# A modulated transformer block with two attentions and product-key expert lookup

A Trainium2 kernel in raw Bass, and a series of changes to it. Each change is traced through the code, then its result is given.

The kernel is written with explicit semaphores, one instruction stream per engine. Weights are split chunk by chunk: ScalarE copies a high part (`z_high`), the Vector engine or GpSimd subtracts it in place to leave the low part (`W_INL` lies on `W_IN`), and the Tensor engine sums products of parts for each of the 34 entries of `TILES` into PSUM bank n % 4. Beside the tile loop the Vector engine runs `ada`, one `MOD` column at a time, on weights that the sync queue streams through `BESIDE` and `RING`. Attention over 16 units, the output projection and the expert lookup follow, and reuse the space of the finished weights. Counting semaphores such as `s_tile`, `s_zh`, `s_zl`, `s_zlp`, `s_ada` and `s_sq` order all of this.

## The inputs

The reference program's inputs, by name, type and shape:

~~~text
x: float32 [1, 256, 1024]
c: float32 [1, 1024]
positions: int32 [1, 256]
w_ada: float32 [1, 1024, 6144]
b_ada: float32 [1, 6144]
g_mix: float32 [1, 1024]
w_in: float32 [1, 1024, 2592]
g_qa: float32 [1, 768]
w_uq: float32 [1, 768, 768]
g_kva: float32 [1, 256]
w_ukv: float32 [1, 256, 1024]
rel_bias: float32 [32, 8]
w_out: float32 [1, 1024, 1024]
g_ffn: float32 [1, 1024]
w_pq: float32 [1, 1024, 1024]
peer_keys: float32 [1, 8, 2, 128, 64]
peer_u: float32 [1, 16384, 1024]
peer_v: float32 [1, 16384, 1024]
g_final: float32 [1024]
~~~

## The kernel

This version passes the check below. Parts that the changes do not touch are left out, as marked.

~~~python
from contextlib import ExitStack
import numpy as np
import concourse.bass as bass
from concourse import mybir
F32 = mybir.dt.float32
F32R = mybir.dt.float32r
BF16 = mybir.dt.bfloat16
I32 = mybir.dt.int32
U32 = mybir.dt.uint32
ALU = mybir.AluOpType
ACT = mybir.ActivationFunctionType
AX = mybir.AxisListType
P = 128
T = 256
TT = T // P
D = 1024
KD = D // P
EPS = 1e-6
Q_LORA, KV_LORA = 768, 256
CQ, CKV = Q_LORA // P, KV_LORA // P
HEADS = 8
NOPE, ROPE, HDIM = 64, 32, 64
MLA_SCALE = float((NOPE + ROPE) ** -0.5)
MOBA_SCALE = float(HDIM ** -0.5)
PAIRS = HEADS // 2
NKEYS = 128
PH = 8
TOPK = 16
GT = 8
GROUPS = T // GT
ACT_ROWS = 6
LAST_U = 28
BLOCKS = NKEYS
LOWEST = -3.0e38
MASKED = -1.0e30
THETA = 10000.0
SH_A, SC_A, GT_A, SH_F, SC_F, GT_F = (KD * i for i in range(6))
ADA = 6 * KD
ADA_FIRST = 2 * KD
ADA_BESIDE = 2 * KD
ADA_RING = ADA - ADA_BESIDE
V_B, V_GMIX, V_GQA, V_GKVA, V_GFFN = 0, 48, 56, 62, 64
V_INV, V_SGN, V_EPS = 72, 73, 74
NVEC = 76
TWO_PI = 2.0 * np.pi
C1 = 6.28125
C2 = float(np.float32(TWO_PI - C1).view(np.int32) & ~0xFFF)
C2 = float((np.float32(TWO_PI - C1).view(np.int32) & np.int32(~0xFFF)).view(np.float32))
C3 = float(np.float32(TWO_PI - C1 - C2))
ROUND = 12582912.0
PI_IN = 3.1415925
HALF_PI = float(np.float32(np.pi / 2))
TILES = ([("cq", i) for i in range(CQ)] + [("ckv", i) for i in range(CKV)] + [("kr", 0), ("kr", 1)]
         + [("mq", i) for i in range(PAIRS)] + [("mk", i) for i in range(PAIRS)]
         + [("mv", i) for i in range(TT)]
         + [("qn", i) for i in range(PAIRS)] + [("qr", i) for i in range(4)]
         + [("kn", i) for i in range(PAIRS)] + [("v", i) for i in range(TT)])
Z_TILES = TILES.index(("qn", 0))
Z_CHUNKS, UQ_CHUNKS = 22, 8
CHUNKS = Z_CHUNKS + UQ_CHUNKS + 2
POOL_LOWS = [c for c in range(CHUNKS) if c % 2 == 1]
def last_chunk(n):
    kind, i = TILES[n]
    if kind == "mv":
        return Z_CHUNKS - 1
    if kind in ("qn", "qr"):
        return Z_CHUNKS + i + (PAIRS if kind == "qr" else 0)
    if kind in ("kn", "v"):
        return CHUNKS - 2 + (kind == "v")
    return n
DVE_READS = ("cq", "ckv", "kr", "qr")
ACT_READS = ("mq", "mk", "mv", "qn", "kn", "v")
def tile_no(kind, i=0):
    return TILES.index((kind, i))
def dve_reads(n):
    return sum(kind in DVE_READS for kind, _ in TILES[:n + 1])
def act_reads(n):
    return sum(kind in ACT_READS for kind, _ in TILES[:n + 1])
def build(nc, consts, vecs, c_row, positions, xT, w_ada, w_in, w_uq, w_ukv, rel, w_out, w_pq, keys, u_tab, v_tab,
          g_final, out):
    base = (nc.sbuf_base + 63) // 64 * 64
    def place(name, at, shape, dt=F32):
        return nc.alloc_sbuf_tensor_at(name, shape, dt, offset=base + 4 * at)
    AG = place("AG", 0, [P, BLOCKS, T])
    W_IN = place("W_IN", 0, [P, 22, KD, P])
    W_UQ = place("W_UQ", 22528, [P, 8, CQ, P])
    W_UKV = place("W_UKV", 28672, [P, 2, D])
    W_INL = place("W_INL", 0, [P, Z_CHUNKS, D], F32R)
    W_UQL = place("W_UQL", 22528, [P, UQ_CHUNKS, CQ * P], F32R)
    W_UKVL = place("W_UKVL", 28672, [P, 2, D], F32R)
    WUH = place("WUH", 4608, [P, 2, CQ * P], F32R)
    SILU = place("SILU", 30720, [P, D])
    BT = place("BT", 22528, [P, HEADS, T])
    QN = place("QN", 0, [P, HEADS, T])
    QR = place("QR", 2048, [P, HEADS, T])
    OT = place("OT", 4096, [P, KD, T])
    OTL = place("OTL", 4096, [P, KD, T], F32R)
    RT = place("RT", 4096, [P, 2, T])
    W_OP = place("W_OP", 6144, [P, KD + PH, D])
    W_OPL = place("W_OPL", 6144, [P, KD + PH, D], F32R)
    W_OPH = place("W_OPH", 28672, [P, 2, D], F32R)
    KEYS = place("KEYS", 24576, [P, PH, 2 * NKEYS])
    SC = place("SC", 28672, [P, TT * PH, 2, NKEYS])
    TI = place("TI", 24576, [P, TT * PH, 2, TOPK])
    BEST = place("BEST", 25088, [P, TT * PH, TOPK])
    POS = place("POS", 25344, [P, TT * PH, TOPK], U32)
    WK = place("WK", 25600, [P, 2, 2, NKEYS])
    CAND = place("CAND", 26112, [P, 2, TOPK, TOPK])
    TV = place("TV", 26624, [P, 2, 2, TOPK])
    TIU = place("TIU", 26688, [P, 2, 2, TOPK], U32)
    BV = place("BV", 26752, [P, 2, TOPK])
    PU = place("PU", 26784, [P, 2, TOPK], U32)
    AIU = place("AIU", 25600, [P, 2, TT * PH, TOPK], U32)
    AIF = place("AIF", 26112, [P, 2, TT * PH, TOPK])
    EQ = place("EQ", 26880, [P, 4, TOPK, TOPK])
    GSUM = place("GSUM", 27904, [P, TT * PH])
    GREC = place("GREC", 27920, [P, TT * PH])
    XT = place("XT", 32768, [P, KD, T])
    HT = place("HT", 34816, [P, KD, T])
    HTL = place("HTL", 34816, [P, KD, T], F32R)
    OTH = place("OTH", 34816, [P, KD, T], F32R)
    OHI = place("OHI", 34816, [P, 2, GT, P])
    DIAG = place("DIAG", 34816, [P, KD, P])
    WH = place("WH", 34816, [P, 2, T], F32R)
    WL = place("WL", 35328, [P, 2, T], F32R)
    QM = place("QM", 36864, [P, HEADS, T])
    H2H = place("H2H", 36864, [P, KD, T], F32R)
    X1 = place("X1", 36864, [P, TT, D])
    ANG = place("ANG", 38912, [P, 3, T])
    KM = place("KM", 38912, [P, PAIRS, T])
    KN = place("KN", 39936, [P, PAIRS, T])
    H2L = place("H2L", 38912, [P, KD, T], F32R)
    GTB = place("GTB", 38912, [P, D])
    GFB = place("GFB", 39936, [P, D])
    VM = place("VM", 40960, [P, TT, 512])
    VN = place("VN", 41984, [P, TT, 512])
    QP = place("QP", 40960, [P, PH, T])
    GTOK = place("GTOK", 40960, [P, TT * PH, TOPK])
    ITOK = place("ITOK", 41216, [P, 2, TT * PH, TOPK])
    RANKED = place("RANKED", 41728, [P, 3, T])
# ... lines 141 to 144 left out
    BESIDE = (place("BESIDE0", 39936, [P, D]), place("BESIDE1", 41984, [P, D]), place("BESIDE2", 31744, [P, D]))
    RING = place("RING", 43008, [P, 4, D])
    HTH = place("HTH", 43008, [P, KD, T], F32R)
    WZH = place("WZH", 45056, [P, 2, D], F32R)
    WVH = place("WVH", 34816, [P, 2, D], F32R)
    CQH = place("CQH", 49152, [P, CQ + CKV, T], F32R)
    CQL = place("CQL", 47104, [P, CQ + CKV, T], F32R)
    CQT = place("CQT", 47104, [P, CQ + CKV, T])
    S = place("S", 47104, [P, 2, 2, T])
    PR = place("PR", 48128, [P, 2, 2, T])
    HI = place("HI", 47104, [P, 2, D], F32R)
    OHJ = place("OHJ", 47104, [P, 2, GT, P])
    AWAY = place("AWAY", 49152, [P, 2, GT, P])
    SQ = place("SQ", 49152, [P, KD, T])
    PT = place("PT", 49152, [P, 2, 2, 2, P])
    LO = place("LO", 49152, [P, 2, D], F32R)
    EPI = place("EPI", 47104, [P, TT, 2, D])
    KR = place("KR", 51200, [P, T])
    COS = place("COS", 51456, [P, T])
    SIN = place("SIN", 51712, [P, T])
    RSTD = place("RSTD", 51968, [P, T])
    CONST = place("CONST", 52224, [P, 512])
    IDENT, IOTA, MASK = CONST[:, 0:128], CONST[:, 128:256], CONST[:, 256:512]
    ONES = place("ONES", 52736, [P, P])
    VEC = place("VEC", 52864, [P, NVEC])
    MOD = place("MOD", 52952, [P, ADA])
    GAIN1 = place("GAIN1", 53000, [P, KD])
    GAIN2 = place("GAIN2", 53008, [P, KD])
    NMAX = place("NMAX", 53040, [P, 2, 2])
    SUM = place("SUM", 53048, [P, 2, 2])
    REC = place("REC", 53056, [P, 2, 2])
    SSQ = place("SSQ", 53064, [P, 3, TT])
    with ExitStack() as ctx:
        PS = ctx.enter_context(nc.psum_tensor("PS", [P, 8, 512], F32))
        def sem(name):
            return ctx.enter_context(nc.semaphore(name))
# ... lines 181 to 211 left out
        S_BANK = (4, 5, 2, 3)
        UNITS = [(g, qt) for g in range(2 * PAIRS) for qt in range(TT)]
        WIN_SPLIT = [0, 1, 2, 4, 6, 8, 10, 12, 14, 16, 18, 20, 22]
        def win_part(c):
            return [c < b for b in WIN_SPLIT[1:]].index(True)
        @block.sync
        def _(sp):
            sp.dma_start(SILU[:], c_row.partition_broadcast(P)).then_inc(s_c, 16)
            def load_ada(c):
                if c >= 4 and c != ADA_FIRST + ADA_BESIDE + c % 4:
                    sp.wait_ge(s_ada, c - 3)
                sp.dma_start(RING[:, c % 4, :], w_ada[c]).then_inc(s_ring[c % 4], 16)
            def load_in(c):
                sp.dma_start(W_IN[:, c].rearrange("p k n -> p (k n)"), w_in[:, c * D:(c + 1) * D])\
                  .then_inc(s_win[win_part(c)], 16)
            for c in range(4):
                load_ada(c)
            sp.dma_start(XT[:], xT).then_inc(s_x, 16)
            sp.dma_start(VEC[:], vecs).then_inc(s_vec, 16)
            sp.dma_start(CONST[:], consts).then_inc(s_const, 16)
            sp.dma_start(ANG[:, 0, :].bitcast(I32), positions.partition_broadcast(P)).then_inc(s_pos, 16)
            for c in range(4, ADA_FIRST):
                load_ada(c)
            def load_beside(c):
                if c >= ADA_FIRST + 3:
                    sp.wait_ge(s_ada, c - 2)
                sp.dma_start(BESIDE[c % 3][:], w_ada[c]).then_inc(s_beside[c % 3], 16)
# ... lines 239 to 252 left out
            for a in range(3):
                load_beside(ADA_FIRST + Z_CHUNKS - 9 + a)
            sp.wait_ge(s_tile, Z_TILES)
            for c in range(ADA_FIRST + ADA_BESIDE, ADA):
                load_ada(c)
            for j in range(4):
                sp.wait_ge(s_ada, ADA - 3 + j)
                sp.dma_start(RING[:, j, :], u_tab[j]).then_inc(s_ring[j], 16)
            with sp.Fori(1, BLOCKS // 4) as i:
# ... lines 262 to 279 left out
        def z_parts(c):
            if c < Z_CHUNKS:
                return W_IN[:, c].rearrange("p k n -> p (k n)"), WZH[:, c % 2, :], W_INL[:, c, :]
            c -= Z_CHUNKS
            if c < UQ_CHUNKS:
                return W_UQ[:, c].rearrange("p k n -> p (k n)"), WUH[:, c % 2, :], W_UQL[:, c, :]
            return W_UKV[:, c - UQ_CHUNKS, :], WVH[:, c % 2, :], W_UKVL[:, c - UQ_CHUNKS, :]
        @block.gpsimd
        def _(pool):
            nc.gpsimd.memset(ONES[:], 1.0).then_inc(s_ones, 1)
            nc.gpsimd.memset(QM[:], 0.0).then_inc(s_zero, 1)
            for c in POOL_LOWS:
                pool.wait_ge(s_zh, c + 1)
                a, h, to = z_parts(c)
                nc.gpsimd.tensor_tensor(to, a, h.bitcast(F32), ALU.subtract).then_inc(s_zlp, 1)
                if c in (17, 19):
                    for k in range(2) if c == 17 else range(2, CQ + CKV):
                        pool.wait_ge(s_lath, k + 1)
                        nc.gpsimd.tensor_tensor(CQL[:, k, :], CQT[:, k, :], CQH[:, k, :].bitcast(F32), ALU.subtract)\
                          .then_inc(s_latl, 1)
                if c == POOL_LOWS[1]:
                    pool.wait_ge(s_tile, 4)
                    nc.gpsimd.memset(QN[:], 0.0).then_inc(s_zeroq, 1)
                    nc.gpsimd.memset(QR[:], 0.0).then_inc(s_zeroq, 1)
            for g in range(2 * PAIRS):
                pool.wait_ge(s_oth, g + 1)
                nc.gpsimd.tensor_tensor(OTL[:, g, :], OT[:, g, :], OTH[:, g, :].bitcast(F32), ALU.subtract)\
                  .then_inc(s_otl, 1)
                if g == 2 * PAIRS - 2:
                    pool.wait_ge(s_wh, 1)
                    nc.gpsimd.tensor_tensor(W_OPL[:, 0, :], W_OP[:, 0, :], W_OPH[:, 0, :].bitcast(F32), ALU.subtract)\
                      .then_inc(s_wlp, 1)
        @block.scalar
        def _(act):
# ... lines 314 to 318 left out
            def root(n, width, bank, to):
                act.wait_ge(s_ssq, n + 1)
                nc.scalar.activation(to[:], PS[:, bank, 0:T], ACT.Sqrt, bias=VEC[:, V_EPS:V_EPS + 1],
                                     scale=1.0 / width).then_inc(s_root, 1)
            act.wait_ge(s_vec, 16)
            root(0, D, 5, RSTD)
            def z_high(c):
# ... lines 326 to 337 left out
                elif c >= 2:
                    act.wait_ge(s_tile, [last_chunk(n) for n in range(len(TILES))].index(c - 2) + 1
                                if c - 2 != Z_CHUNKS - 1 else Z_TILES)
                nc.scalar.copy(to, src).then_inc(s_zh, 1)
            def latent_high(k):
                act.wait_ge(s_lat, k + 1)
                nc.scalar.copy(CQH[:, k, :], CQT[:, k, :]).then_inc(s_lath, 1)
            def load_out(c):
                src, ready = (w_out, s_wout) if c < KD else (w_pq, s_wpq)
                act.dma_start(W_OP[:, c, :], src[:, c % KD].rearrange("p k n -> p (k n)")).then_inc(ready[c % KD // 4], 16)
# ... lines 348 to 354 left out
            for n, (kind, i) in enumerate(TILES):
                bank = n % 4
                for c in range(last_chunk(n - 1) + 3 if n else 2, min(last_chunk(n) + 3, CHUNKS)):
                    z_high(c)
                if kind in ACT_READS:
                    act.wait_ge(s_tile, n + 1)
                if kind in ("cq", "ckv"):
                    act.wait_ge(s_dread, n + 1)
                    nc.scalar.activation(SQ[:, n, :], CQT[:, n, :], ACT.Square).then_inc(s_sq, 1)
                elif kind in ("mq", "qn"):
                    to = QM if kind == "mq" else QN
                    act.wait_ge(s_zero if kind == "mq" else s_zeroq, 1)
                    nc.scalar.copy(to[0:64, 2 * i, :], PS[0:64, bank, 0:T])
                    nc.scalar.copy(to[64:128, 2 * i + 1, :], PS[64:128, bank, 0:T]).then_inc(s_aread, 1)
                elif kind in ("mk", "kn"):
                    nc.scalar.copy((KM if kind == "mk" else KN)[:, i, :], PS[:, bank, 0:T]).then_inc(s_aread, 1)
                elif kind in ACT_READS:
                    nc.scalar.copy((VM if kind == "mv" else VN)[:, i, :], PS[:, bank, :]).then_inc(s_aread, 1)
                if n == tile_no("kn") - 1:
                    act.wait_ge(s_ada, ADA_FIRST + ADA_BESIDE)
                if n == 6:
                    act.wait_ge(s_ang, 1)
                    nc.scalar.activation(SIN[:], ANG[:, 1, :], ACT.Sin).then_inc(s_trig, 1)
                    nc.scalar.activation(COS[:], ANG[:, 2, :], ACT.Sin).then_inc(s_trig, 1)
                if n == 9:
                    act.wait_ge(s_xn, KD)
                    root(1, Q_LORA, 4, RSTD)
                if n == 13:
                    act.wait_ge(s_lat, CQ)
                    root(2, KV_LORA, 5, RSTD)
                if n == len(TILES) - 1:
                    act.dma_start(BT[:], rel).then_inc(s_bias, 16)
                if n == 14:
                    for k in range(CQ):
                        latent_high(k)
                if n == 16:
                    for k in range(CQ, CQ + CKV):
                        latent_high(k)
            def high(c):
                act.wait_ge((s_wout if c < KD else s_wpq)[c % KD // 4], 64)
                if 2 <= c < KD + 2:
                    act.wait_ge(s_y, c - 1)
                elif c >= KD + 2:
                    act.wait_ge(s_q, c - KD - 1)
                nc.scalar.copy(W_OPH[:, c % 2, :], W_OP[:, c, :]).then_inc(s_wh, 1)
            N = len(UNITS)
            for step in range(N + 3):
                if step < N:
                    load_out(step)
                if step == N - 1:
                    act.dma_start(KEYS[:], keys).then_inc(s_keys, 16)
                if step < N:
                    u, b = step, step % 2
                    W = P * (UNITS[u][1] + 1)
                    act.wait_ge(s_nm, u + 1)
                    if u >= 2:
                        act.wait_ge(s_t, u - 1)
                    for j in range(2):
                        ins = nc.scalar.activation(PR[:, b, j, 0:W], S[:, b, j, 0:W], ACT.Exp,
# ... lines 414 to 450 left out
            def u_step(j, at, first=False):
                act.wait_ge(s_ring[j], at * 4 + (ADA_RING * 4 + 16))
                if not first or j >= 2:
                    act.wait_ge(s_umm, at + j - 1)
                nc.scalar.copy(HI[:, j % 2, :], RING[:, j, :]).then_inc(s_uh, 1)
                if not first or j >= 2:
                    nc.scalar.activation(AG[:, bass.ds(at + j - 2, 1), :].rearrange("p o t -> p (o t)"),
                                         PS[:, (j + 2) % 4, 0:T], ACT.Gelu).then_inc(s_gelu, 1)
# ... lines 459 to 476 left out
            def away(j, g):
                for t in range(ACT_ROWS):
                    ins = nc.scalar.activation(AWAY[:, j, t, :], IOTA, ACT.Abs, bias=RANKED[:, 1, bass.ds(g * GT + t, 1)])
                ins.then_inc(s_away, 1)
            def onehot_i(j, g):
                act.wait_ge(s_away, g + 1)
                nc.scalar.activation(OHI[:, j, 0:ACT_ROWS], AWAY[:, j, 0:ACT_ROWS], ACT.Relu, scale=-1.0, bias=1.0)\
                  .then_inc(s_ohi, 1)
# ... lines 485 to 499 left out
            def v_step(j, at, first=False):
                act.wait_ge(s_ring[j], at * 4 + ((ADA_RING + BLOCKS) * 4 + 16))
                if not first or j >= 2:
                    act.wait_ge(s_vmm, at + j - 1)
                if first and j == 0:
                    act.wait_ge(s_gmm, GROUPS)
                nc.scalar.copy(HI[:, j % 2, :], RING[:, j, :]).then_inc(s_vh, 1)
                if first and j == 0:
                    act.wait_ge(s_gated, GROUPS)
                nc.scalar.copy(WH[:, j % 2, :], AG[:, bass.ds(at + j, 1), :].rearrange("p o t -> p (o t)"))\
                  .then_inc(s_vh, 1)
# ... lines 511 to 523 left out
        def _(dve):
            V = nc.vector
            done = [0]
            def step(ins):
                ins.then_inc(s_d, 1)
                done[0] += 1
                dve.wait_ge(s_d, done[0])
            def ada(c):
                if ADA_FIRST <= c < ADA_FIRST + ADA_BESIDE:
                    dve.wait_ge(s_beside[c % 3], 16 * ((c - ADA_FIRST) // 3 + 1))
                    w = BESIDE[c % 3][:]
                else:
                    dve.wait_ge(s_ring[c % 4], 16 * ((c if c < ADA_FIRST else c - ADA_BESIDE) // 4 + 1))
                    w = RING[:, c % 4, :]
                V.tensor_tensor_reduce(w, w, SILU[:], 1.0, 0.0, ALU.mult, ALU.add, MOD[:, c:c + 1]).then_inc(s_ada, 1)
            dve.wait_ge(s_silu, 1)
            for c in range(12):
# ... lines 541 to 543 left out
            for k in range(KD):
                V.tensor_tensor(HT[:, k, :], XT[:, k, :], RSTD[:], ALU.mult).then_inc(s_xn, 1)
            for c in range(12, ADA_FIRST):
                ada(c)
            dve.wait_ge(s_ada, ADA_FIRST)
            step(V.tensor_tensor(MOD[:, 0:ADA_FIRST], MOD[:, 0:ADA_FIRST], VEC[:, V_B:V_B + ADA_FIRST], ALU.add))
            V.scalar_tensor_tensor(out=GAIN1[:], in0=MOD[:, SC_A:SC_A + KD], scalar=1.0,
                                   in1=VEC[:, V_GMIX:V_GMIX + KD], op0=ALU.add, op1=ALU.mult).then_inc(s_gain, 1)
            dve.wait_ge(s_gain, 1)
            dve.wait_ge(s_xn, KD)
            def z_low(c):
                if c not in POOL_LOWS:
                    dve.wait_ge(s_zh, c + 1)
                    a, h, to = z_parts(c)
                    V.tensor_tensor(to, a, h.bitcast(F32), ALU.subtract).then_inc(s_zl, 1)
            for k in range(KD + 1):
                if k < KD:
                    dve.wait_ge(s_hh, k + 1)
                    V.tensor_scalar(HT[:, k, :], HT[:, k, :], GAIN1[:, k:k + 1], MOD[:, SH_A + k:SH_A + k + 1],
                                    ALU.mult, ALU.add).then_inc(s_h, 1)
                if k >= 1:
                    dve.wait_ge(s_h, k)
                    V.tensor_tensor(HTL[:, k - 1, :], HT[:, k - 1, :], HTH[:, k - 1, :].bitcast(F32), ALU.subtract)\
                     .then_inc(s_hl, 1)
            z_low(0)
            z_low(1)
            rotated = [0]
            def rotate(n, i):
                a, b = PS[:, n % 4, 0:T], PS[:, (n + 1) % 4, 0:T]
                dve.wait_ge(s_tile, n + 2)
                dve.wait_ge(s_rope, 1 + rotated[0])
                V.tensor_tensor(RT[:, 0, :], a, COS[:], ALU.mult).then_inc(s_dread, 1)
                V.tensor_tensor(RT[:, 1, :], b, SIN[:], ALU.mult).then_inc(s_dread, 1)
                dve.wait_ge(s_dread, dve_reads(n + 1))
                if i is None:
                    V.tensor_tensor(KR[:], RT[:, 0, :], RT[:, 1, :], ALU.add).then_inc(s_rope, 1)
                else:
                    for h in range(4):
                        r = slice(32 * h, 32 * h + 32)
                        ins = V.tensor_tensor(QR[r, 4 * i + h, :], RT[r, 0, :], RT[r, 1, :], ALU.add)
                    ins.then_inc(s_rope, 1)
                rotated[0] += 1
            def latent(k):
                gain = V_GQA + k if k < CQ else V_GKVA + k - CQ
                V.scalar_tensor_tensor(out=CQT[:, k, :], in0=CQT[:, k, :], scalar=VEC[:, gain:gain + 1], in1=RSTD[:],
                                       op0=ALU.mult, op1=ALU.mult).then_inc(s_lat, 1)
            LATENTS = {11: (0, 1, 2), 12: (3, 4, 5), 14: (6, 7)}
            ADA_NONE = (4, 9, 14, 18, 20, 21)
            made = ADA_FIRST
            for n, (kind, i) in enumerate(TILES):
                if kind in ("cq", "ckv"):
                    dve.wait_ge(s_tile, n + 1)
                    V.tensor_copy(CQT[:, n, :], PS[:, n % 4, 0:T]).then_inc(s_dread, 1)
                for c in range(last_chunk(n - 1) + 3 if n else 2, min(last_chunk(n) + 3, CHUNKS)):
                    z_low(c)
                if n == 4:
                    dve.wait_ge(s_vec, 16)
                    dve.wait_ge(s_pos, 16)
                    step(V.tensor_copy(ANG[:, 1, :], ANG[:, 0, :].bitcast(I32)))
                    step(V.tensor_scalar(ANG[:, 0, :], ANG[:, 1, :], VEC[:, V_INV:V_INV + 1], None, ALU.mult))
                    step(V.tensor_scalar(ANG[:, 1, :], ANG[:, 0, :], 1.0 / TWO_PI, ROUND, ALU.mult, ALU.add))
                    step(V.tensor_scalar(ANG[:, 1, :], ANG[:, 1, :], ROUND, None, ALU.subtract))
                    for c in (C1, C2, C3):
                        step(V.scalar_tensor_tensor(out=ANG[:, 0, :], in0=ANG[:, 1, :], scalar=-c, in1=ANG[:, 0, :],
                                                    op0=ALU.mult, op1=ALU.add))
                    step(V.tensor_scalar(ANG[:, 1, :], ANG[:, 0, :], PI_IN, -PI_IN, ALU.min, ALU.max))
                    step(V.scalar_tensor_tensor(out=ANG[:, 2, :], in0=ANG[:, 1, :], scalar=-1.0, in1=ANG[:, 1, :],
                                                op0=ALU.mult, op1=ALU.max))
                    V.tensor_scalar(ANG[:, 2, :], ANG[:, 2, :], -1.0, HALF_PI, ALU.mult, ALU.add).then_inc(s_ang, 1)
                if (kind, i) == ("kr", 1):
                    dve.wait_ge(s_trig, 2)
                    V.tensor_scalar(SIN[:], SIN[:], VEC[:, V_SGN:V_SGN + 1], None, ALU.mult).then_inc(s_rope, 1)
                    dve.wait_ge(s_rope, 1)
                    dve.wait_ge(s_const, 16)
                    rotate(n - 1, None)
                if kind == "qr" and i % 2 == 1:
                    dve.wait_ge(s_zeroq, 2)
                    rotate(n - 1, i // 2)
                if n == 10:
                    dve.wait_ge(s_root, 2)
                    step(V.reciprocal(RSTD[:], RSTD[:]))
                if n == 14:
                    dve.wait_ge(s_root, 3)
                    step(V.reciprocal(RSTD[:], RSTD[:]))
                for k in LATENTS.get(n, ()):
                    latent(k)
                if n >= 2 and n not in ADA_NONE and made < ADA - KD:
                    ada(made)
                    made += 1
            N = len(UNITS)
            def low_part(c):
                dve.wait_ge(s_wh, c + 1)
                V.tensor_tensor(W_OPL[:, c, :], W_OP[:, c, :], W_OPH[:, c % 2, :].bitcast(F32), ALU.subtract)\
                 .then_inc(s_wl, 1)
            for at in range(N + 1):
                if at < N:
                    u, b = at, at % 2
                    g, qt = UNITS[u]
                    W = P * (qt + 1)
                    dve.wait_ge(s_s, u + 1)
                    if u >= 2:
                        dve.wait_ge(s_p, u - 1)
                    if g == PAIRS and qt == 0:
                        dve.wait_ge(s_bias, 16)
                        V.tensor_tensor(BT[:], BT[:], MASK.unsqueeze(1).broadcast_to([P, HEADS, T]), ALU.add)\
                         .then_inc(s_mask, 1)
                        dve.wait_ge(s_mask, 1)
                    if g < PAIRS:
                        V.scalar_tensor_tensor(out=S[:, b, :, 0:W],
                                               in0=PS[:, S_BANK[u % 4], 0:2 * W].rearrange("p (j k) -> p j k", j=2),
                                               scalar=MLA_SCALE,
                                               in1=MASK[:, T - W:T].unsqueeze(1).broadcast_to([P, 2, W]),
                                               op0=ALU.mult, op1=ALU.add).then_inc(s_sm, 1)
                    else:
                        h = 2 * (g - PAIRS)
                        V.scalar_tensor_tensor(out=S[:, b, :, 0:W],
                                               in0=PS[:, S_BANK[u % 4], 0:2 * W].rearrange("p (j k) -> p j k", j=2),
                                               scalar=MOBA_SCALE, in1=BT[:, h:h + 2, T - W:T],
                                               op0=ALU.mult, op1=ALU.add).then_inc(s_sm, 1)
                    dve.wait_ge(s_sm, u + 1)
                    V.tensor_reduce(NMAX[:, b, :], S[:, b, :, 0:W], AX.X, ALU.max, negate=True).then_inc(s_nm, 1)
                    if at % 2 == 1:
                        ada(made + at // 2)
                if at >= 1:
                    u, b = at - 1, (at - 1) % 2
                    W = P * (UNITS[u][1] + 1)
# ... lines 670 to 673 left out
                    ins.then_inc(s_pn, 1)
            dve.wait_ge(s_ada, ADA)
            step(V.tensor_tensor(MOD[:, ADA_FIRST:ADA], MOD[:, ADA_FIRST:ADA],
                                 VEC[:, V_B + ADA_FIRST:V_B + ADA], ALU.add))
# ... lines 678 to 680 left out
            for d in range(KD):
                dve.wait_ge(s_y, d + 1)
                V.scalar_tensor_tensor(out=XT[:, d, :], in0=PS[:, d % 4, 0:T],
                                       scalar=MOD[:, GT_A + d:GT_A + d + 1], in1=XT[:, d, :],
                                       op0=ALU.mult, op1=ALU.add).then_inc(s_x1, 1)
                low_part(d + 2)
            dve.wait_ge(s_root, 4)
            step(V.reciprocal(RSTD[:], RSTD[:]))
            for k in range(KD):
                V.scalar_tensor_tensor(out=HT[:, k, :], in0=XT[:, k, :], scalar=GAIN2[:, k:k + 1], in1=RSTD[:],
                                       op0=ALU.mult, op1=ALU.mult).then_inc(s_h2, 1)
            for k in range(KD):
                dve.wait_ge(s_h2h, k + 1)
                V.scalar_tensor_tensor(out=H2L[:, k, :], in0=HT[:, k, :], scalar=MOD[:, SH_F + k:SH_F + k + 1],
                                       in1=H2H[:, k, :].bitcast(F32), op0=ALU.add, op1=ALU.subtract).then_inc(s_h2l, 1)
            for h in range(PH - 2):
                low_part(KD + 2 + h)
            def low(j, at):
                dve.wait_ge(s_uh, at + j + 1)
                V.tensor_tensor(LO[:, j % 2, :], RING[:, j, :], HI[:, j % 2, :].bitcast(F32), ALU.subtract)\
                 .then_inc(s_ul, 1)
            PAIR = range(2)
            HALVES = [(a, p) for a in PAIR for p in range(2)]
            STEPS = 37
            with dve.Fori(0, TT * PH // 2) as w:
                count = [0]
                def ranked(ins):
                    ins.then_inc(s_tk, 1)
                    count[0] += 1
                def settled(steps):
                    dve.wait_ge(s_tk, w * STEPS + (count[0] - steps))
                    V.sem_inc(s_held, 1)
# ... lines 713 to 767 left out
                STEPS_DONE = count[0]
# ... lines 769 to 800 left out
            V.tensor_copy(ONE16[:], ONES[:]).then_inc(s_z16, 1)
            V.tensor_scalar(NI16[:], IOTA, IDENT[:, 0:1], -1.0, ALU.mult, ALU.mult).then_inc(s_z16, 1)
            for k in range(KD):
                ins = V.tensor_scalar(DIAG[:, k, :], IDENT, MOD[:, GT_F + k:GT_F + k + 1], None, ALU.mult)
# ... lines 805 to 809 left out
            V.tensor_copy(RANKED[:, 0, :], PS[:, 6, 0:T]).then_inc(s_ranked, 1)
            V.tensor_scalar(RANKED[:, 1, :], PS[:, 6, T:2 * T], -1.0, None, ALU.mult).then_inc(s_ranked, 1)
            V.tensor_copy(RANKED[:, 2, :], PS[:, 6, T:2 * T]).then_inc(s_ranked, 1)
            with dve.Fori(LAST_U, BLOCKS // 4) as i:
# ... lines 814 to 819 left out
            def onehot_j(j, g):
                for t in range(ACT_ROWS, GT):
                    V.tensor_scalar(OHI[:, j, t, :], IOTA, RANKED[:, 2, bass.ds(g * GT + t, 1)], None, ALU.is_equal)
                dve.wait_ge(s_z, g + 1)
                V.scalar_tensor_tensor(out=OHJ[:, j], in0=PS[:, 2 * j:2 * j + 2, :].rearrange("p b (t i) -> p (b t) i", i=P),
                                       scalar=0.0, in1=RANKED[:, 0, bass.ds(g * GT, GT)].unsqueeze(2).broadcast_to([P, GT, P]),
                                       op0=ALU.is_equal, op1=ALU.mult).then_inc(s_ohj, 1)
            def gated(j, g):
                a = AG[:, :, bass.ds(g * GT, GT)]
                V.tensor_tensor(a, PS[:, 4 + 2 * j:6 + 2 * j, :].rearrange("p b (t i) -> p i (b t)", i=P), a, ALU.mult)\
                 .then_inc(s_gated, 1)
# ... lines 831 to 842 left out
            def v_low(j, at):
                dve.wait_ge(s_vh, at * 2 + (2 * j + 2))
                V.tensor_tensor(LO[:, j % 2, :], RING[:, j, :], HI[:, j % 2, :].bitcast(F32), ALU.subtract)\
                 .then_inc(s_vl, 1)
                V.tensor_tensor(WL[:, j % 2, :], AG[:, bass.ds(at + j, 1), :].rearrange("p o t -> p (o t)"),
                                WH[:, j % 2, :].bitcast(F32), ALU.subtract).then_inc(s_e1, 1)
            with dve.Fori(0, BLOCKS // 4) as i:
                for j in range(4):
# ... lines 851 to 854 left out
            for tt in range(TT):
                step(V.tensor_tensor(EPI[:, tt, 0, :], PS[:, 2 * tt:2 * tt + 2, :].rearrange("p a b -> p (a b)"), GTB[:],
                                     ALU.mult))
                V.tensor_tensor(EPI[:, tt, 1, :], EPI[:, tt, 0, :], X1[:, tt, :], ALU.add).then_inc(s_e2, 1)
            dve.wait_ge(s_e4, 1)
            step(V.reciprocal(SSQ[:, 2, :], SSQ[:, 1, :]))
            dve.wait_ge(s_gf, 16)
            for tt in range(TT):
                V.scalar_tensor_tensor(out=EPI[:, tt, 0, :], in0=EPI[:, tt, 1, :], scalar=SSQ[:, 2, tt:tt + 1],
                                       in1=GFB[:], op0=ALU.mult, op1=ALU.mult).then_inc(s_e5, 1)
        @block.tensor
        def _(pe):
            mm = nc.tensor.matmul
            def sum_squares(bank, first, count):
                for k in range(count):
                    ins = mm(PS[:, bank, 0:T], ONES[:], SQ[:, first + k, :], start=(k == 0), stop=(k == count - 1))
                ins.then_inc(s_ssq, 1)
# ... lines 872 to 874 left out
            def wait_low(c):
                if c in POOL_LOWS:
                    pe.wait_ge(s_zlp, POOL_LOWS.index(c) + 1)
                else:
                    pe.wait_ge(s_zl, c + 1 - sum(p < c for p in POOL_LOWS))
            def stationary_in_parts(o, c, wh, wl, hi, lo, count):
                pe.wait_ge(s_zh, c + 1)
                if c == Z_CHUNKS:
                    pe.wait_ge(s_lath, CQ + CKV)
                for k in range(count):
                    if c == 0:
                        pe.wait_ge(s_hh, k + 1)
                    mm(o, wh[:, k, :], hi[:, k, :], start=(k == 0), stop=False)
                if c == Z_CHUNKS:
                    pe.wait_ge(s_latl, CQ + CKV)
                for k in range(count):
                    if c == 0:
                        pe.wait_ge(s_hl, k + 1)
                    mm(o, wh[:, k, :], lo[:, k, :], start=False, stop=False)
                wait_low(c)
                for k in range(count):
                    ins = mm(o, wl[:, k, :], hi[:, k, :], start=False, stop=(k == count - 1))
                return ins
            def moving_in_parts(o, c, wh, wl, hi, lo, tt, at, count, first, last):
                t = slice(tt * P, (tt + 1) * P)
                pe.wait_ge(s_zh, c + 1)
                for k in range(count):
                    w = wh[:, k * 512:(k + 1) * 512]
                    mm(o, hi[:, at + k, t], w, start=(first and k == 0), stop=False)
                    mm(o, lo[:, at + k, t], w, start=False, stop=False)
                wait_low(c)
                for k in range(count):
                    ins = mm(o, hi[:, at + k, t], wl[:, k * 512:(k + 1) * 512], start=False, stop=(last and k == count - 1))
                return ins
            for n, (kind, i) in enumerate(TILES):
# ... lines 910 to 916 left out
                if kind in ("qn", "qr"):
                    wh = WUH[:, c % 2, :].rearrange("p (k n) -> p k n", k=CQ)
                    wl = W_UQL[:, c - Z_CHUNKS, :].rearrange("p (k n) -> p k n", k=CQ)
                    ins = stationary_in_parts(o, c, wh, wl, CQH[:, 0:CQ], CQL[:, 0:CQ], CQ)
                elif kind == "kn":
                    r = slice(i * CKV * P, (i + 1) * CKV * P)
                    wh = WVH[:, c % 2, r].rearrange("p (k n) -> p k n", k=CKV)
                    wl = W_UKVL[:, 0, r].rearrange("p (k n) -> p k n", k=CKV)
                    ins = stationary_in_parts(o, c, wh, wl, CQH[:, CQ:], CQL[:, CQ:], CKV)
                elif kind == "v":
                    ins = moving_in_parts(PS[:, bank, :], c, WVH[:, c % 2, :], W_UKVL[:, 1, :], CQH, CQL, i, CQ, CKV, True, True)
                elif kind == "mv" and i == 0:
                    for q in range(4):
                        for tt in range(TT):
# ... lines 931 to 933 left out
                                ins.then_inc(s_tile, 1)
                        if q < 3:
                            ins.then_inc(s_mv, 1)
                elif kind != "mv":
                    wh = WZH[:, c % 2, :].rearrange("p (k n) -> p k n", k=KD)
                    wl = W_INL[:, c, :].rearrange("p (k n) -> p k n", k=KD)
                    ins = stationary_in_parts(o, c, wh, wl, HTH, HTL, KD)
                if kind != "mv":
                    ins.then_inc(s_tile, 1)
                if (kind, i) == ("kr", 1):
                    pe.wait_ge(s_sq, KD + CQ + CKV)
                    sum_squares(4, 0, CQ)
                    sum_squares(5, CQ, CKV)
            N = len(UNITS)
            pe.wait_ge(s_aread, act_reads(len(TILES) - 1))
            pe.wait_ge(s_rope, 4)
            def scores(u):
                g, qt = UNITS[u]
                W = P * (qt + 1)
                if u >= 4:
                    pe.wait_ge(s_sm, u - 3)
                for j in range(2):
                    o, q = PS[:, S_BANK[u % 4], j * W:(j + 1) * W], slice(qt * P, (qt + 1) * P)
                    h = 2 * (g % PAIRS) + j
                    if g < PAIRS:
                        mm(o, QN[:, h, q], KN[:, g, 0:W], start=True, stop=False)
                        ins = mm(o, QR[:, h, q], KR[:, 0:W], start=False, stop=True)
                    else:
                        ins = mm(o, QM[:, h, q], KM[:, g - PAIRS, 0:W], start=True, stop=True)
                ins.then_inc(s_s, 1)
# ... lines 964 to 1011 left out
            def square(k):
                pe.wait_ge(s_sq, KD + CQ + CKV + k + 1)
                ins = mm(PS[:, 4, 0:T], ONES[:], SQ[:, k, :], start=(k == 0), stop=(k == KD - 1))
                if k == KD - 1:
                    ins.then_inc(s_ssq, 1)
# ... lines 1017 to 1032 left out
            for n in range(TT * PH):
                tt, h = n // PH, n % PH
                pe.wait_ge(s_qc, h + 1 if tt == 0 else PH)
                if n >= 4:
                    pe.wait_ge(s_sc, n - 3)
# ... lines 1038 to 1078 left out
            def differences(j, g, tt):
                for q in range(2):
                    o = PS[:, 2 * j + q, :]
                    at = bass.ds(g * GT + (4 * q - tt * P), 4)
                    mm(o, J16[:, tt, :], ID16[:, at].unsqueeze(2).broadcast_to([P, 4, P]), start=True, stop=False)
                    ins = mm(o, ONE16[:], NI16[:].unsqueeze(1).broadcast_to([P, 4, P]), start=False, stop=True)
                ins.then_inc(s_z, 1)
            def gate_block(j, g):
                pe.wait_ge(s_ohi, g + 1)
                pe.wait_ge(s_ohj, g + 1)
                for t in range(GT):
                    ins = mm(PS[:, 4 + 2 * j + t // 4, (t % 4) * P:(t % 4 + 1) * P], OHJ[:, j, t, :], OHI[:, j, t, :],
                             start=True, stop=True)
                ins.then_inc(s_gmm, 1)
# ... lines 1093 to 1137 left out
def t5_bucket(n):
    nf = np.maximum(n, 16).astype(np.float32)
    large = 16 + (np.log(nf / np.float32(16)) / np.float32(np.log(64.0)) * np.float32(16)).astype(np.int32)
    return np.where(n < 16, n, np.minimum(large, 31))
def kernel(x, c, positions, w_ada, b_ada, g_mix, w_in, g_qa, w_uq, g_kva, w_ukv, rel_bias, w_out, g_ffn, w_pq,
# ... lines 1143 to 1146 left out
    A = np.asarray
    def cols(v):
        return A(v).reshape(-1, P).T
    def stationary(w):
        k, n = w.shape
        return w.reshape(k // P, P, n // P, P).transpose(1, 2, 0, 3)
# ... lines 1153 to 1171 left out
    order = np.concatenate([np.arange(kr0), np.tile(kr0 + np.arange(ROPE), 4), np.tile(kr0 + swap, 4),
# ... lines 1173 to 1203 left out
    aps = [nc.dram_tensor(n, a.shape, mybir.dt.from_np(a.dtype), kind="ExternalInput").ap() for n, a in arrays.items()]
    out = nc.dram_tensor("out", (T, D), F32, kind="ExternalOutput").ap()
# ... lines 1206 to 1209 left out
~~~

## The check

Each version is built for the chip and then run in the instruction-level simulator with its race detector on. The run must end, and the outputs must be finite and agree with the reference within bounds. A version can fail by a data race (a PSUM bank conflict among them), a semaphore race, a deadlock, NaN or inf, wrong values, a read of memory that it has not written, or a refusal by the build. The simulator fills memory that was never written with NaN and refuses most reads of bytes that still belong to an earlier tile.

## Change 1, to the kernel above

~~~diff
--- before.py
+++ after.py
@@ -58,7 +58,7 @@
 Z_TILES = TILES.index(("qn", 0))
 Z_CHUNKS, UQ_CHUNKS = 22, 8
 CHUNKS = Z_CHUNKS + UQ_CHUNKS + 2
-POOL_LOWS = [c for c in range(CHUNKS) if c % 2 == 1]
+POOL_LOWS = [c for c in range(CHUNKS) if c % 3 == 2]
 def last_chunk(n):
     kind, i = TILES[n]
     if kind == "mv":
@@ -292,8 +292,8 @@
                 pool.wait_ge(s_zh, c + 1)
                 a, h, to = z_parts(c)
                 nc.gpsimd.tensor_tensor(to, a, h.bitcast(F32), ALU.subtract).then_inc(s_zlp, 1)
-                if c in (17, 19):
-                    for k in range(2) if c == 17 else range(2, CQ + CKV):
+                if c == 17:
+                    for k in range(CQ + CKV):
                         pool.wait_ge(s_lath, k + 1)
                         nc.gpsimd.tensor_tensor(CQL[:, k, :], CQT[:, k, :], CQH[:, k, :].bitcast(F32), ALU.subtract)\
                           .then_inc(s_latl, 1)
@@ -588,37 +588,38 @@
                 V.scalar_tensor_tensor(out=CQT[:, k, :], in0=CQT[:, k, :], scalar=VEC[:, gain:gain + 1], in1=RSTD[:],
                                        op0=ALU.mult, op1=ALU.mult).then_inc(s_lat, 1)
             LATENTS = {11: (0, 1, 2), 12: (3, 4, 5), 14: (6, 7)}
-            ADA_NONE = (4, 9, 14, 18, 20, 21)
+            ADA_NONE = (5, 6, 18, 20, 21)
             made = ADA_FIRST
             for n, (kind, i) in enumerate(TILES):
                 if kind in ("cq", "ckv"):
                     dve.wait_ge(s_tile, n + 1)
                     V.tensor_copy(CQT[:, n, :], PS[:, n % 4, 0:T]).then_inc(s_dread, 1)
-                for c in range(last_chunk(n - 1) + 3 if n else 2, min(last_chunk(n) + 3, CHUNKS)):
-                    z_low(c)
-                if n == 4:
-                    dve.wait_ge(s_vec, 16)
-                    dve.wait_ge(s_pos, 16)
-                    step(V.tensor_copy(ANG[:, 1, :], ANG[:, 0, :].bitcast(I32)))
-                    step(V.tensor_scalar(ANG[:, 0, :], ANG[:, 1, :], VEC[:, V_INV:V_INV + 1], None, ALU.mult))
-                    step(V.tensor_scalar(ANG[:, 1, :], ANG[:, 0, :], 1.0 / TWO_PI, ROUND, ALU.mult, ALU.add))
-                    step(V.tensor_scalar(ANG[:, 1, :], ANG[:, 1, :], ROUND, None, ALU.subtract))
-                    for c in (C1, C2, C3):
-                        step(V.scalar_tensor_tensor(out=ANG[:, 0, :], in0=ANG[:, 1, :], scalar=-c, in1=ANG[:, 0, :],
-                                                    op0=ALU.mult, op1=ALU.add))
-                    step(V.tensor_scalar(ANG[:, 1, :], ANG[:, 0, :], PI_IN, -PI_IN, ALU.min, ALU.max))
-                    step(V.scalar_tensor_tensor(out=ANG[:, 2, :], in0=ANG[:, 1, :], scalar=-1.0, in1=ANG[:, 1, :],
-                                                op0=ALU.mult, op1=ALU.max))
-                    V.tensor_scalar(ANG[:, 2, :], ANG[:, 2, :], -1.0, HALF_PI, ALU.mult, ALU.add).then_inc(s_ang, 1)
-                if (kind, i) == ("kr", 1):
+                    if n == 5:
+                        dve.wait_ge(s_vec, 16)
+                        dve.wait_ge(s_pos, 16)
+                        step(V.tensor_copy(ANG[:, 1, :], ANG[:, 0, :].bitcast(I32)))
+                        step(V.tensor_scalar(ANG[:, 0, :], ANG[:, 1, :], VEC[:, V_INV:V_INV + 1], None, ALU.mult))
+                        step(V.tensor_scalar(ANG[:, 1, :], ANG[:, 0, :], 1.0 / TWO_PI, ROUND, ALU.mult, ALU.add))
+                        step(V.tensor_scalar(ANG[:, 1, :], ANG[:, 1, :], ROUND, None, ALU.subtract))
+                        for c in (C1, C2, C3):
+                            step(V.scalar_tensor_tensor(out=ANG[:, 0, :], in0=ANG[:, 1, :], scalar=-c, in1=ANG[:, 0, :],
+                                                        op0=ALU.mult, op1=ALU.add))
+                        step(V.tensor_scalar(ANG[:, 1, :], ANG[:, 0, :], PI_IN, -PI_IN, ALU.min, ALU.max))
+                        step(V.scalar_tensor_tensor(out=ANG[:, 2, :], in0=ANG[:, 1, :], scalar=-1.0, in1=ANG[:, 1, :],
+                                                    op0=ALU.mult, op1=ALU.max))
+                        V.tensor_scalar(ANG[:, 2, :], ANG[:, 2, :], -1.0, HALF_PI, ALU.mult, ALU.add).then_inc(s_ang, 1)
+                elif kind == "kr" and i == 0:
                     dve.wait_ge(s_trig, 2)
                     V.tensor_scalar(SIN[:], SIN[:], VEC[:, V_SGN:V_SGN + 1], None, ALU.mult).then_inc(s_rope, 1)
                     dve.wait_ge(s_rope, 1)
                     dve.wait_ge(s_const, 16)
-                    rotate(n - 1, None)
-                if kind == "qr" and i % 2 == 1:
-                    dve.wait_ge(s_zeroq, 2)
-                    rotate(n - 1, i // 2)
+                    rotate(n, None)
+                elif kind == "qr" and i % 2 == 0:
+                    if i == 0:
+                        dve.wait_ge(s_zeroq, 2)
+                    rotate(n, i // 2)
+                for c in range(last_chunk(n - 1) + 3 if n else 2, min(last_chunk(n) + 3, CHUNKS)):
+                    z_low(c)
                 if n == 10:
                     dve.wait_ge(s_root, 2)
                     step(V.reciprocal(RSTD[:], RSTD[:]))
~~~

The change gives GpSimd every third low part, gathers all `CQL` subtractions after chunk 17, moves the `ANG` work and `ADA_NONE`, and runs `rotate` at a pair's first tile, ahead of `z_low`. Two things are to be checked: whether both tiles `rotate` awaits need only low parts issued before it, and whether `s_lath` can reach `CQ + CKV` without any low part GpSimd issues after chunk 17.

On the first `kr` tile, n = 8, `dve.wait_ge(s_tile, n + 2)` asks for 10, so for tiles 8 and 9 and chunks 8 and 9. Up to n = 17 the `z_low` loop at tile n issues chunk n + 2, so chunk 9 was issued at n = 7; chunk 8 is GpSimd's. For `qr`, n = 24 asks for 26, chunks 26 and 27: 27 was issued at n = 23 and 26 is GpSimd's. n = 26 asks for 28, chunks 28 and 29: 28 was issued at n = 24 and 29 is GpSimd's. No low part that `rotate` needs stands behind it.

`POOL_LOWS` is now 2, 5, 8, 11, 14, 17, 20, 23, 26, 29, so the block under `if c == 17:` does run. ScalarE makes the last two `latent_high` calls at n = 16, after `act.wait_ge(s_tile, n + 1)`, 17. Tile 16 and those before it need lows to chunk 16: GpSimd's share ends at 14, and the Vector engine issues 16 at n = 14. There `s_lat` also reaches 8, behind the root that ScalarE takes at n = 13. So `s_lath` reaches 8 with chunk 20 unissued, and GpSimd goes on.

Verdict: it passes the check.

Result: the version passed the check.

## Change 2, on top of change 1

~~~diff
--- before.py
+++ after.py
@@ -382,6 +382,8 @@
                 if n == 13:
                     act.wait_ge(s_lat, CQ)
                     root(2, KV_LORA, 5, RSTD)
+                if Z_TILES <= n < Z_TILES + KD:
+                    load_out(n - Z_TILES)
                 if n == len(TILES) - 1:
                     act.dma_start(BT[:], rel).then_inc(s_bias, 16)
                 if n == 14:
@@ -941,7 +943,7 @@
                     ins = stationary_in_parts(o, c, wh, wl, HTH, HTL, KD)
                 if kind != "mv":
                     ins.then_inc(s_tile, 1)
-                if (kind, i) == ("kr", 1):
+                if (kind, i) == ("kr", 0):
                     pe.wait_ge(s_sq, KD + CQ + CKV)
                     sum_squares(4, 0, CQ)
                     sum_squares(5, CQ, CKV)
~~~

The change adds `load_out` calls for `KD` chunks during the tiles from `Z_TILES` and issues both `sum_squares` after the first `kr` tile. Two things are to be checked: whether `s_sq` can reach `KD + CQ + CKV` without the second `kr` tile, and whether 64 on `s_wout` means that no DMA into those `W_OP` chunks is outstanding when `high` reads them.

The wait `pe.wait_ge(s_sq, KD + CQ + CKV)` asks for 16. Beyond the first `KD`, eight counts come from the `ACT.Square` on tiles 0 to 7, each behind `act.wait_ge(s_dread, n + 1)`. The Vector engine makes those copies at n = 0 to 7, the last after `s_tile` 8, and enters `rotate` at n = 8, past all of them. The second `kr` tile is not needed, so this place holds.

The added `load_out(n - Z_TILES)` runs at n = 20 to 27 and starts DMAs into `W_OP` chunks 0 to 7. The step loop still has `load_out(step)` under `if step < N:`, with N = 16, so chunks 0 to 7 are loaded again. `load_out` starts its DMA with no wait ahead of it. At step 0 a second DMA into chunk 0 starts while the one from tile 20 is unawaited. The Trainium skill's DMA page says that data descriptors on one ring carry no barrier, so a shared queue does not order the two writes: a data race.

`s_wout[0]` now collects 8 × 16 = 128. The 64 in `high` can come from the first four loads, with the repeats still writing bytes it reads.

Verdict: it fails with a data race.

Result: the version failed with a data race.

~~~text
RaceCondition: Single-core race (core 0)
WRITE(W_OP_64) without proper synchronization with prior op WRITE(W_OP_64) that updates s_wout0 to 16, but this WRITE only waited on s_wout0 >= 0. Both are SDMA packets (numbered per (queue, engine) ring, over the whole run, in the order their producers registered them): prior is packets on HWDGE queue of Activation (qActDynamicHW) engines 0,1,2,3,4,5,6,7,8,9,10,11,12,13,14,15 (#0 on engine 0); current is packets on HWDGE queue of Activation (qActDynamicHW) engines 0,1,2,3,4,5,6,7,8,9,10,11,12,13,14,15 (#9 on engine 0): same ring (engine 0), but no packet from #0 up to (not including) #9 carri [cut]
[cut]
~~~

## Change 3, to the kernel above

~~~diff
--- before.py
+++ after.py
@@ -382,6 +382,8 @@
                 if n == 13:
                     act.wait_ge(s_lat, CQ)
                     root(2, KV_LORA, 5, RSTD)
+                if Z_TILES <= n < Z_TILES + KD:
+                    load_out(n - Z_TILES)
                 if n == len(TILES) - 1:
                     act.dma_start(BT[:], rel).then_inc(s_bias, 16)
                 if n == 14:
@@ -615,10 +617,13 @@
                     V.tensor_scalar(SIN[:], SIN[:], VEC[:, V_SGN:V_SGN + 1], None, ALU.mult).then_inc(s_rope, 1)
                     dve.wait_ge(s_rope, 1)
                     dve.wait_ge(s_const, 16)
-                    rotate(n - 1, None)
-                if kind == "qr" and i % 2 == 1:
-                    dve.wait_ge(s_zeroq, 2)
-                    rotate(n - 1, i // 2)
+                    rotate(n, None)
+                elif kind == "qr" and i % 2 == 0:
+                    if i == 0:
+                        dve.wait_ge(s_zeroq, 2)
+                    rotate(n, i // 2)
+                for c in range(last_chunk(n - 1) + 3 if n else 2, min(last_chunk(n) + 3, CHUNKS)):
+                    z_low(c)
                 if n == 10:
                     dve.wait_ge(s_root, 2)
                     step(V.reciprocal(RSTD[:], RSTD[:]))
@@ -627,7 +632,7 @@
                     step(V.reciprocal(RSTD[:], RSTD[:]))
                 for k in LATENTS.get(n, ()):
                     latent(k)
-                if n >= 2 and n not in ADA_NONE and made < ADA - KD:
+                if n >= 2 and n != 18 and made < ADA - KD:
                     ada(made)
                     made += 1
             N = len(UNITS)
@@ -940,7 +945,7 @@
                     ins = stationary_in_parts(o, c, wh, wl, HTH, HTL, KD)
                 if kind != "mv":
                     ins.then_inc(s_tile, 1)
-                if (kind, i) == ("kr", 1):
+                if (kind, i) == ("kr", 0):
                     pe.wait_ge(s_sq, KD + CQ + CKV)
                     sum_squares(4, 0, CQ)
                     sum_squares(5, CQ, CKV)
~~~

The change adds `load_out` calls from `Z_TILES`, passes `n` to `rotate`, adds a `z_low` loop after the rotations, thins the `ada` exclusions and moves `sum_squares` to the first `kr` tile. Two things are to be checked: whether `rotate(n, None)` reads the banks of the two `kr` tiles, and whether each chunk's high part is subtracted exactly once, with `s_zl` counting it once.

The branch is still `if (kind, i) == ("kr", 1):`, so `rotate(n, None)` runs with n = 9. It takes `PS[:, n % 4, 0:T]` and `PS[:, (n + 1) % 4, 0:T]`, banks 1 and 2, after `s_tile` 11. The `kr` tiles are 8 and 9, in banks 0 and 1; tile 10 is `("mq", 0)`. `KR` would mix the wrong tiles, a fault met only at n = 9.

The `z_low` loop ahead of the `ANG` work is not removed, and the same loop now stands after the rotations too. At n = 0 both run c = 2, an even chunk and so the Vector engine's. `W_IN` and `W_INL` are both placed at 0. The first subtract overwrites chunk 2, and the second reads it as `W_IN` behind only `dve.wait_ge(s_zh, c + 1)`, which already passed. The Trainium skill's VectorE page says that the pipeline flush does not make a same-engine read-after-write safe. The read races with the write.

Even in order, the result would be the weight less twice its high part, and `s_zl` counts chunk 2 twice. `W_OP` chunks 0 to 7 are also loaded twice, from tile 20 on, long after this.

Verdict: it fails with a data race.

Result: the version failed with a data race.

~~~text
RaceCondition: Single-core race (core 0)
READ(W_IN_50) without proper synchronization with prior op WRITE(W_INL_53) which is DVE instruction #62, but this READ is only synchronized with DVE instructions through #60.
Prior Instruction I-1443 : DVE TensorTensor wait:S[s_zh]>=3 out=[dt.float32r@W_INL_53_set+2048:[[22528, 128], [1, 1024]]] in=[dt.float32@W_IN_50_set+2048:[[22528, 128], [1, 1024]], dt.float32@WZH_115_set:[[2048, 128], [1, 1024]]] op=AluOpType.subtract  update:S[s_zl]++1
Current Instruction I-1445 : DVE TensorTensor wait:S[s_zh]>=3 out=[dt.float32r@W_INL_53_set+2048:[[22528, 128], [1, 1024]]] in=[dt.float32@W_IN_50_set+2048:[[22528, 128], [1, 1024]], dt.float32@WZH_115_set:[[2048, 128], [1, 1024]]] op=AluOpType.subtract  update:S[s_zl]++1
~~~

## Change 4, on top of change 1

~~~diff
--- before.py
+++ after.py
@@ -941,7 +941,7 @@
                     ins = stationary_in_parts(o, c, wh, wl, HTH, HTL, KD)
                 if kind != "mv":
                     ins.then_inc(s_tile, 1)
-                if (kind, i) == ("kr", 1):
+                if (kind, i) == ("kr", 0):
                     pe.wait_ge(s_sq, KD + CQ + CKV)
                     sum_squares(4, 0, CQ)
                     sum_squares(5, CQ, CKV)
~~~

The change issues the two `sum_squares` groups after the first `kr` tile instead of the second. Two things are to be checked: whether `s_sq` can reach `KD + CQ + CKV` without the second `kr` tile, for which `rotate` holds the Vector engine, and whether banks 4 and 5 have no reader left when the groups start.

Tile 8 is `("kr", 0)`, so `pe.wait_ge(s_sq, KD + CQ + CKV)`, 16, now stands between tiles 8 and 9. Beyond the first `KD`, eight counts come from the `ACT.Square` on tiles 0 to 7, each behind `act.wait_ge(s_dread, n + 1)`. The Vector engine makes those copies at n = 0 to 7, the last after `s_tile` 8, and is held in `rotate(n, None)` only at n = 8. ScalarE's wait for `s_ang` at n = 6 is met by work at n = 5. So 16 is reached with `rotate` still waiting; tile 9 follows, its low part issued at n = 7, and `s_tile` gets to the 10 that `rotate` wants.

Tiles write bank n % 4, so never 4 or 5. No printed line reads bank 4 earlier. Bank 5 was read by `root(0, D, 5, RSTD)` ahead of ScalarE's tile loop. `HT` is scaled by that `RSTD`, tile 0 is made from `HT`, and the first of the eight squares follows tile 0, so the read is over. The next readers, `root(1, Q_LORA, 4, RSTD)` and `root(2, KV_LORA, 5, RSTD)`, wait for `s_ssq` 2 and 3, which these two groups supply.

Verdict: it passes the check.

Result: the version passed the check.

## Change 5, on top of change 4

~~~diff
--- before.py
+++ after.py
@@ -58,7 +58,7 @@
 Z_TILES = TILES.index(("qn", 0))
 Z_CHUNKS, UQ_CHUNKS = 22, 8
 CHUNKS = Z_CHUNKS + UQ_CHUNKS + 2
-POOL_LOWS = [c for c in range(CHUNKS) if c % 3 == 2]
+POOL_LOWS = [c for c in range(CHUNKS) if c % 2 == 1]
 def last_chunk(n):
     kind, i = TILES[n]
     if kind == "mv":
@@ -370,7 +370,7 @@
                     nc.scalar.copy((KM if kind == "mk" else KN)[:, i, :], PS[:, bank, 0:T]).then_inc(s_aread, 1)
                 elif kind in ACT_READS:
                     nc.scalar.copy((VM if kind == "mv" else VN)[:, i, :], PS[:, bank, :]).then_inc(s_aread, 1)
-                if n == tile_no("kn") - 1:
+                if n == Z_TILES:
                     act.wait_ge(s_ada, ADA_FIRST + ADA_BESIDE)
                 if n == 6:
                     act.wait_ge(s_ang, 1)
@@ -382,6 +382,8 @@
                 if n == 13:
                     act.wait_ge(s_lat, CQ)
                     root(2, KV_LORA, 5, RSTD)
+                if Z_TILES <= n < Z_TILES + KD:
+                    load_out(n - Z_TILES)
                 if n == len(TILES) - 1:
                     act.dma_start(BT[:], rel).then_inc(s_bias, 16)
                 if n == 14:
@@ -399,9 +401,9 @@
                 nc.scalar.copy(W_OPH[:, c % 2, :], W_OP[:, c, :]).then_inc(s_wh, 1)
             N = len(UNITS)
             for step in range(N + 3):
-                if step < N:
-                    load_out(step)
-                if step == N - 1:
+                if 5 <= step < 5 + KD:
+                    load_out(KD + step - 5)
+                elif step == 5 + KD:
                     act.dma_start(KEYS[:], keys).then_inc(s_keys, 16)
                 if step < N:
                     u, b = step, step % 2
@@ -588,7 +590,6 @@
                 V.scalar_tensor_tensor(out=CQT[:, k, :], in0=CQT[:, k, :], scalar=VEC[:, gain:gain + 1], in1=RSTD[:],
                                        op0=ALU.mult, op1=ALU.mult).then_inc(s_lat, 1)
             LATENTS = {11: (0, 1, 2), 12: (3, 4, 5), 14: (6, 7)}
-            ADA_NONE = (5, 6, 18, 20, 21)
             made = ADA_FIRST
             for n, (kind, i) in enumerate(TILES):
                 if kind in ("cq", "ckv"):
@@ -628,7 +629,7 @@
                     step(V.reciprocal(RSTD[:], RSTD[:]))
                 for k in LATENTS.get(n, ()):
                     latent(k)
-                if n >= 2 and n not in ADA_NONE and made < ADA - KD:
+                if n >= 2 and n != 18 and made < ADA - KD:
                     ada(made)
                     made += 1
             N = len(UNITS)
~~~

The change returns odd chunks to GpSimd, runs `ada` on every tile from 2 to 26 except 18, moves the `s_ada` wait to `Z_TILES`, and issues `load_out` and the `KEYS` load earlier. Two things are to be checked: whether `s_ada` reaches its threshold without anything ScalarE issues after that wait, and whether each `W_OP` chunk is loaded once, over `W_INL` chunks already read.

The moved wait asks `s_ada` for `ADA_FIRST + ADA_BESIDE`, 32. The Vector engine enters its tile loop past `dve.wait_ge(s_ada, ADA_FIRST)`, 16, and `if n >= 2 and n != 18` adds one per tile, so n = 2 to 17 make 32. Through n = 17 it needs high parts to chunk 18, `s_trig` 2, `s_root` 3 and `s_tile` 10. ScalarE issues `z_high(18)` at n = 16, the third root at n = 13 and both `ACT.Sin` at n = 6, all before n = 20. `load_beside` waits for `s_ada` at c - 2, a count the Vector engine itself makes. Nothing behind the wait is needed. `ada(32)`, now at n = 19, waits for a load behind `sp.wait_ge(s_tile, Z_TILES)`, but the last low part that the Vector engine owes tile 19, chunk 20, was issued at n = 18.

`load_out(n - Z_TILES)` covers chunks 0 to 7 at n = 20 to 27, and `load_out(KD + step - 5)` covers 8 to 15 at steps 5 to 12: each once, four per semaphore, exactly the 64 in `high`. `W_OP` starts at word 6144, so its chunk c lies on `W_INL` chunk c + 6. Chunks 0 to 7 lie on 6 to 13, and ScalarE has passed `s_tile` 21. Chunks 8 to 15 lie on 14 to 21, after `s_tile` 34. `KEYS`, at step 13, lies on `W_UQL`, finished by then too.

Verdict: it passes the check.

Result: the version passed the check.

## Change 6, on top of change 4

~~~diff
--- before.py
+++ after.py
@@ -588,7 +588,7 @@
                 V.scalar_tensor_tensor(out=CQT[:, k, :], in0=CQT[:, k, :], scalar=VEC[:, gain:gain + 1], in1=RSTD[:],
                                        op0=ALU.mult, op1=ALU.mult).then_inc(s_lat, 1)
             LATENTS = {11: (0, 1, 2), 12: (3, 4, 5), 14: (6, 7)}
-            ADA_NONE = (5, 6, 18, 20, 21)
+            ADA_NONE = (4, 9, 14, 18, 20, 21)
             made = ADA_FIRST
             for n, (kind, i) in enumerate(TILES):
                 if kind in ("cq", "ckv"):
~~~

The change sets `ADA_NONE` to `(4, 9, 14, 18, 20, 21)`, which alters the tiles at which the Vector engine runs `ada`. Two things are to be checked: whether `made` still reaches `ADA - KD` by the last tile, so that every `MOD` column is computed, and whether `s_ada` reaches `ADA_FIRST + ADA_BESIDE` without work ScalarE issues after waiting for it.

The test `if n >= 2 and n not in ADA_NONE and made < ADA - KD` starts from `made` = 16 and stops at 40, so it needs 24 tiles. Of n = 2 to 33, 32 tiles, six are excluded, which leaves 26. Tiles 2 to 19 give 14 and take `made` to 30; 22 and 23 take it to 32; 24 to 31 take it to 40. In the attention loop `ada(made + at // 2)` at odd `at` from 1 to 15 then covers columns 40 to 47. With the 16 before the tile loop, all 48 columns are computed and `dve.wait_ge(s_ada, ADA)` is met.

ScalarE waits for 32 at `tile_no("kn") - 1`, n = 27, and the Vector engine supplies the 32nd count with `ada(31)` at n = 23. Ahead of that it has `z_low` calls up to chunk 27, which want `s_zh` 28; ScalarE issues `z_high(27)` at its own n = 23. By n = 27 it has issued chunk 31, the last. `load_beside(31)` waits for `s_ada` 29, which the Vector engine makes itself. Nothing the count needs stands behind ScalarE's wait.

Verdict: it passes the check.

Result: the version passed the check.
